# A change to a kernel

A Trainium2 kernel in Tile. Each change is traced through the code before it is run; then its result is given, and at the end why.

## The inputs

From the reference program:

~~~python
D_MODEL = 1024
BATCH = 1
SEQ = 256
DEPTH = 2
D_MIX = D_MODEL
HEAD_DIM = 64
A_HEADS = 6
A_DIM = A_HEADS * HEAD_DIM
IDX_HEADS = 4
IDX_DIM = 64
TOPK_MAX = 256
Q_BLOCK = 128
B_HEADS = 6
B_DK = 64
B_DV = 64
B_DIM = B_HEADS * B_DV
HGRN_CHUNK = 64
C_GROUPS = 4
C_DIM = D_MIX - A_DIM - B_DIM
C_GROUP_DIM = C_DIM // C_GROUPS
C_CHUNK = 128
ROPE_THETA = 10000.0
F_DENSE = 2816
N_EXPERTS = 8
TOP_K = 2
F_EXPERT = 3584
N_DENSE = (DEPTH + 1) // 2
N_MOE = DEPTH // 2
EPS = 1e-6
IN_WIDTHS = (A_DIM, HEAD_DIM, HEAD_DIM, IDX_HEADS * IDX_DIM, IDX_DIM, IDX_HEADS, B_HEADS * B_DK, B_HEADS * B_DK, B_HEADS * B_DV, B_HEADS * B_DV, 2 * C_DIM)
IN_DIM = sum(IN_WIDTHS)
N_MEM = 256
SC_WIDTH = D_MODEL // 2
SC_GROUPS = 8
CONV_K = 3
POOL_WIDTH = D_MODEL // 2
POOL_WINDOWS = (2, 4, 8, 16)
POOL_GROUP = POOL_WIDTH // len(POOL_WINDOWS)
EVEN_IN = 3 * SC_WIDTH + POOL_WIDTH
EVEN_MIX = SC_WIDTH + POOL_WIDTH
ML_HEADS = 4
ML_HEAD_DIM = 128
ML_WIDTH = ML_HEADS * ML_HEAD_DIM
def setup_inputs(seed=0):
    out = dict(first_inputs(seed))
    for name, value in second_inputs(seed + 1).items():
        if name != "x":
            out[name + "_2"] = value
    return out
def setup_inputs(seed=0):
    import zlib
    import numpy as np
    out = dict(_drawn_inputs(seed))
    spreads = {}
    factors = {'hgrn_out_norm': 4.284,
     'gmlp_vnorm_g': 5.027,
     'gmlp_vnorm_b': 3.792,
     'gmlp_b_s': 6.053,
     'norm_xattn_g_2': 8.0,
     'mem_norm_g_2': 5.849,
     'od_q_norm_g_2': 8.0,
     'od_kv_norm_g_2': 8.0,
     'od_ml_norm_g_2': 3.313}
    for name, (base, spread) in spreads.items():
        noise = np.random.default_rng([zlib.crc32(name.encode()), seed]).standard_normal(out[name].shape)
        drawn = base * np.exp(spread * noise) if base else spread * noise
        out[name] = __import__('jax').numpy.asarray(drawn.astype(out[name].dtype))
    for name, factor in factors.items():
        out[name] = (out[name] * factor).astype(out[name].dtype)
    return out
~~~

## The kernel

This version passes the check below. Parts that the changes do not touch are left out, as marked.

~~~python
import math
from contextlib import ExitStack
import concourse.bass as bass
import concourse.tile as tile
from concourse import mybir
from concourse.masks import make_identity
F32 = mybir.dt.float32
F32R = mybir.dt.float32r
I32 = mybir.dt.int32
U32 = mybir.dt.uint32
AF = mybir.ActivationFunctionType
OP = mybir.AluOpType
AX = mybir.AxisListType
P = 128
D = 1024
T = 256
EPS = 1e-6
NEG = -1.0e38
# ... lines 19 to 24 stand in the diff
        self.n = 0
        self.dbg = {}
    def pool(self, name, bufs=1, psum=False, ctx=None):
        kw = dict(space=bass.MemoryType.PSUM) if psum else {}
        return (ctx or self.ctx).enter_context(self.tc.tile_pool(name=name, bufs=bufs, **kw))
    def t(self, pool, shape, tag, dtype=F32, bufs=None):
        self.n += 1
        kw = {} if bufs is None else dict(bufs=bufs)
        return pool.tile(list(shape), dtype, name=f"{tag}_{self.n}", tag=tag, **kw)
    def c(self, shape, tag, dtype=F32):
        return self.t(self.cst, shape, tag, dtype)
    def acc(self, n=512):
        return self.t(self.psA, [P, 512], "acc")[:, :n]
    def ps(self):
        return self.t(self.psT, [P, 512], "ps")
    def dump(self, name, xs):
        if name in self.dbg:
            for b in range(2):
                self.nc.sync.dma_start(self.dbg[name][:, b, :], xs[b])
# ... lines 44 to 50 left out
    def raw(self, shape, dtype=F32):
# ... lines 52 to 57 left out
    def wsplit(self, r, nkt, n):
# ... lines 59 to 61 left out
        for k0 in range(0, nkt, step):
# ... lines 63 to 67 left out
            parts.append((wh, wl))
# ... lines 69 to 79 left out
        nc.tensor.matmul(ac, hi, wh, start=first, stop=False)
        nc.tensor.matmul(ac, hi, wl, start=False, stop=False)
        nc.tensor.matmul(ac, lo, wh, start=False, stop=last)
    def g_lin_a(self, acts, W, kts, n0, n, accs, done=None, kstep=None):
        kstep = kstep or max(1, min(kts, 2048 // n))
        for k0 in range(0, kts, kstep):
            nk = min(kstep, kts - k0)
            wt = self.wtile(W, k0, nk, n0, n)
            for i, ac in enumerate(accs):
                for k in range(nk):
                    self.mm3(ac, *acts(i, k0 + k), *wt(k), k0 + k == 0, k0 + k == kts - 1)
            yield
        if done:
            done(accs)
    def lin_a(self, *a, **k):
        for _ in self.g_lin_a(*a, **k):
            pass
    def g_lin_b(self, hh, hl, W, kts, n0, nft, cb):
        nc = self.nc
        per = max(1, min(2, 2048 // (kts * P)))
        for f0 in range(0, nft, per):
            nf = min(per, nft - f0)
            acc = self.acc()
            wt = self.wtile(W, 0, kts, n0 + f0 * P, nf * P)
            for f in range(nf):
                ac = acc[:, f * T:(f + 1) * T]
# ... lines 106 to 110 left out
            for f in range(nf):
                cb(f0 + f, acc[:, f * T:(f + 1) * T])
            yield
    def lin_b(self, *a):
        for _ in self.g_lin_b(*a):
            pass
    def down(self, acts, W, kts, nb, done, tail=1, hook=None, order=None):
        accs = [[self.acc() for _ in range(2)] for _ in range(nb)]
        starts = list(order or range(0, kts, 2))
        begin, end = starts[0], starts[-1] + 1
        head, rest = starts[:-tail], starts[-tail:]
        def mms(b, k, w):
            hi, lo = acts(b, k)
            for h in range(2):
                sl = slice(h * 512, (h + 1) * 512)
                self.mm3(accs[b][h], hi, lo, w[0][:, sl], w[1][:, sl], k == begin, k == end)
        for k0 in head:
            wt = self.wtile(W, k0, 2, 0, D)
            for k in range(2):
                for b in range(nb):
                    mms(b, k0 + k, wt(k))
            if hook:
                hook(k0)
        wts = [(k0, self.wtile(W, k0, 2, 0, D)) for k0 in rest]
        for b in range(nb):
            for k0, wt in wts:
                for k in range(2):
                    mms(b, k0 + k, wt(k))
        for b in range(nb):
            done(b, accs[b])
    def weave(self, *gens):
        live = [[g, n, 0.0] for g, n in gens]
        while live:
            for item in list(live):
                g, n, due = item
                item[2] = due + n
                while item[2] >= 1.0:
                    item[2] -= 1.0
                    if next(g, self) is self:
                        live.remove(item)
                        break
# ... lines 152 to 156 left out
    def to_T(self, src, n, hi, lo):
        for g in range(0, n, 4):
            m = min(4, n - g)
            pt = self.ps()
            for q in range(m):
                self.transpose(pt[:, q * P:(q + 1) * P], src[:, (g + q) * P:(g + q + 1) * P], P)
            v = pt[:, :m * P].rearrange("p (a b) -> p a b", b=P)
            self.split(v, hi[:, g:g + m, :], lo[:, g:g + m, :])
# ... lines 165 to 171 left out
    def rstd(self, x, d, own="", junk=None):
# ... lines 173 to 175 left out
        j0, j1 = junk or [self.t(self.sm, [P, 512], "junk", bufs=2)[:, :h] for _ in range(2)]
# ... lines 177 to 198 left out
    def norm_T(self, xs, gcol, shcol=None, full=None, n=8, pools=None, tags=("hTh", "hTl"), known=(None, None), own="", junk=None):
        nc = self.nc
        if full is None:
            hh, hl = (self.t(p, [P, n, T], t, F32R) for p, t in zip(pools or (self.io, self.io), tags))
        rss = []
        for b, x in enumerate(xs):
# ... lines 205 to 227 left out
            rss.append(self.norm_block(x, n, put, known[b], own, junk))
# ... lines 229 to 231 left out
    def tok(self, hh, hl):
        return lambda i, kt: (hh[:, kt, i * P:(i + 1) * P], hl[:, kt, i * P:(i + 1) * P])
    def resid(self, b, accs, gb=None):
        nc = self.nc
        for h, acc in enumerate(accs):
            xs = self.x[b][:, h * 512:(h + 1) * 512]
            if gb is None:
                nc.vector.tensor_tensor(xs, xs, acc, op=OP.add)
            else:
                tmp = self.t(self.sm, [P, 512], "junk", bufs=2)
                nc.vector.tensor_tensor(tmp, acc, gb[:, h * 512:(h + 1) * 512], op=OP.mult)
# ... lines 243 to 247 left out
    def columns(self, tag, items):
        nc = self.nc
        rows = sum(n for _, _, n in items)
        with ExitStack() as ctx:
            r = self.t(self.pool("rows" + tag, 1, ctx=ctx), [rows, P], "rows")
# ... lines 253 to 289 left out
    def load_x(self):
        self.x = []
        for b in range(2):
            x = self.t(self.io, [P, D], f"x{b}")
            self.nc.sync.dma_start(x, self.a["x"][0, b * P:(b + 1) * P, :])
            self.x.append(x)
# ... lines 296 to 349 left out
    def _sin(self, ang, h, turn, out):
# ... lines 351 to 358 left out
        for _ in range(4):
# ... lines 360 to 370 left out
        ap, bufs, abufs = self.adap
        ac = self.t(ap, [P, D], "ada", bufs=abufs)
# ... lines 373 to 392 left out
    def ada_first(self):
        sh, sc, gs = (self.c([P, 8], t + "00") for t in ("sh", "sc", "gs"))
        for _ in self.g_ada(0, 1, sc):
            pass
        for _ in self.g_ada(0, 0, sh):
# ... lines 398 to 400 left out
    def g_ada_norm(self, l, j):
# ... lines 402 to 405 left out
        yield from self.g_ada(l, j + 1, sc)
        g = self.cols["g_ffn" if j else "g_mix"][:, l * 8:l * 8 + 8]
        nc.vector.scalar_tensor_tensor(gs, sc, 1.0, g, op0=OP.add, op1=OP.mult)
        yield from self.g_ada(l, j, sh)
        self.mod[l, j] = (sh, gs)
    def g_ada_gate(self, l, j):
        gb = self.t(self.gates[j], [P, D], f"gb{j}")
        yield from self.g_ada(l, j, gb)
        self.mod[l, j] = gb
    def side_step(self):
        while self.side:
# ... lines 417 to 419 left out
    def side_flush(self):
        while self.side:
# ... lines 422 to 430 left out
    def g_attend(self, pool, j, nh, dv, logits, scale, bias, v, tag, res, halves=1, pb=1):
        nc = self.nc
        nb = j + 1
        S = nb * P
        mx = self.t(pool, [P, nh], tag + "mx", bufs=2)
        sm = self.t(pool, [P, nh], tag + "sm", bufs=2)
        nm = self.t(pool, [P, nh], tag + "nm", bufs=2)
        rs = self.t(pool, [P, nh], tag + "rs", bufs=2)
        p = self.t(pool, [P, nh, T], tag + "p", bufs=pb)
        per = 512 // S
        lists = [list(range(q, nh, halves)) for q in range(halves)]
        groups = [g[i:i + per] for i in range(0, nh, per) for g in lists if g[i:i + per]]
        for grp in groups:
            pt = self.ps()
            for i, h in enumerate(grp):
                v_ = pt[:, i * S:(i + 1) * S]
                logits(h, v_)
                nc.vector.tensor_tensor_reduce(p[:, h, :S], v_, bias, scale, -3.0e38, OP.add, OP.max, mx[:, h:h + 1])
                nc.vector.tensor_scalar(nm[:, h:h + 1], mx[:, h:h + 1], -1.0, None, op0=OP.mult)
                nc.scalar.activation(p[:, h, :S], p[:, h, :S], AF.Exp, bias=nm[:, h:h + 1], accum_out=sm[:, h:h + 1])
            yield
        o = self.ps()
        jobs = [(h, s) for g in groups for h in g for s in range(nb)]
        pend = None
        def finish(grp, pT):
            for q, (h, s) in enumerate(grp):
                nc.tensor.matmul(o[:, h * dv:(h + 1) * dv], pT[:, q, :], v(h, s), start=s == 0, stop=s == nb - 1)
        for g in range(0, len(jobs), 4):
            grp = jobs[g:g + 4]
            pt = self.ps()
            for q, (h, s) in enumerate(grp):
                self.transpose(pt[:, q * P:(q + 1) * P], p[:, h, s * P:(s + 1) * P], P)
            pT = self.t(pool, [P, 4, P], tag + "pT", bufs=2)
            w = len(grp) * P
            nc.scalar.activation(pT.rearrange("p a b -> p (a b)")[:, :w], pt[:, :w], AF.Copy)
            yield
            if pend:
                finish(*pend)
            pend = (grp, pT)
        finish(*pend)
        nc.vector.reciprocal(rs, sm)
        res.extend([o, rs])
    def scaled(self, pool, o, rs, nh, dv, tag, bufs=None):
        r = self.t(pool, [P, nh, dv], tag, bufs=bufs)
        self.nc.vector.tensor_tensor(r, o[:, :nh * dv].rearrange("p (h d) -> p h d", d=dv),
                                     rs[:, :, None].to_broadcast([P, nh, dv]), op=OP.mult)
        return r.rearrange("p h d -> p (h d)")
    def g_dsa(self, pool, st):
        nc = self.nc
        cs, sn = self.rope["A"]
        while not st.get("a2"):
            yield
        accs2 = st["a2"]
        vS = self.t(pool, [P, 2, 64], "dv")
# ... lines 485 to 487 left out
        for b in range(2):
            qk = self.t(pool, [P, 14, 64], "dp", bufs=2)
            qks.append(qk)
# ... lines 491 to 504 left out
        st["dsi"] = (qkT, iw, vS)
        while not st.get("a1"):
            yield
        accs1 = st["a1"]
        for b in range(2):
            s1 = accs1[b][:, :448].rearrange("p (h d) -> p h d", d=64)
            self.rope_apply(s1, qks[b][:, 0:7, :], cs[:, b, :], sn[:, b, :], 7, 32, pool, "drt")
            nc.scalar.activation(vS[:, b, :], accs1[b][:, 448:512], AF.Copy)
# ... lines 513 to 518 left out
    def g_dsa_block(self, pool, j, st):
        nc = self.nc
        while not st.get("dsi"):
            yield
        qkT, iw, vS = st["dsi"]
        S = (j + 1) * P
        score = self.t(pool, [P, T], "dsc", bufs=2)
        pts = []
        for h in range(4):
            bp = 64 * (h % 2)
            if h < 2:
                pts.append(self.ps())
            v = pts[h % 2][:, (h // 2) * S:(h // 2 + 1) * S]
            nc.tensor.matmul(v, qkT[bp:bp + 64, 4 + h // 2, j * P:(j + 1) * P], qkT[bp:bp + 64, 6, :S], start=True, stop=True)
            if h == 0:
                nc.vector.tensor_scalar(score[:, :S], v, 0.0, iw[:, j, 0:1], op0=OP.max, op1=OP.mult)
            else:
                rl = self.t(pool, [P, T], "drl", bufs=2)
                nc.scalar.activation(rl[:, :S], v, AF.Relu)
                nc.vector.scalar_tensor_tensor(score[:, :S], rl[:, :S], iw[:, j, h:h + 1], score[:, :S], op0=OP.mult, op1=OP.add)
        nc.gpsimd.affine_select(score[:, j * P:S], score[:, j * P:S], [[-1, P]], OP.is_ge, NEG, base=0, channel_multiplier=1)
# ... lines 540 to 543 left out
        for r in range(8):
            nc.vector.max(m8, src[:, :S])
            nc.vector.match_replace(w[:, :S], m8, src[:, :S], REPL)
# ... lines 547 to 550 left out
        nc.vector.tensor_scalar(bias[:, :S], w[:, :S], -2.0e38, BIG, op0=OP.is_gt, op1=OP.mult)
        if j == 0:
            nc.gpsimd.affine_select(bias[:, :S], bias[:, :S], [[-1, P]], OP.is_ge, BIG, base=0, channel_multiplier=1)
        def logits(h, ps, j=j, S=S):
            bp = 64 * (h % 2)
            nc.tensor.matmul(ps, qkT[bp:bp + 64, h // 2, j * P:(j + 1) * P], qkT[bp:bp + 64, 3, :S], start=True, stop=True)
        while not st.get("dsa"):
            yield
        res = []
        yield from self.g_attend(pool, j, 6, 64, logits, 0.125, bias[:, :S], lambda h, s: vS[:, s, :], "d", res, halves=2, pb=2)
        ao = self.scaled(pool, *res, 6, 64, "dao", 2)
        yield
        while not st.get("proj"):
            yield
        self.to_T(ao, 3, st["mh"][:, 0:3, j * P:(j + 1) * P], st["ml"][:, 0:3, j * P:(j + 1) * P])
# ... lines 566 to 582 left out
    def g_hgrn(self, pool, l, st):
        nc = self.nc
        while not st.get("f"):
            yield
        qT, fT, vS, sg = st["qT"], st["fT"], st["v"], st["sg"]
# ... lines 588 to 620 left out
        at = self.t(pool, [P, 12, 64], "hat")
# ... lines 622 to 632 left out
        def factors(j):
# ... lines 634 to 644 left out
            nc.vector.tensor_tensor(v(M)[:, :, L:], v(M)[:, :, L:], v(qT)[:, :, L:], op=OP.mult)
            return M
        while not st.get("fq"):
# ... lines 648 to 650 left out
        products(kk, qT, lambda c0, pv: nc.vector.tensor_tensor(at[:, c0:c0 + 6, :], pv, idb, op=OP.mult))
# ... lines 652 to 673 left out
        while not st.get("i"):
            yield
        bos = []
        for b in range(2):
            o = self.ps()
            for h in range(6):
                ov = slice(h * 64, (h + 1) * 64)
                c = h % 2 * 6 + b * 3 + h // 2
                if b:
                    nc.tensor.matmul(o[:, ov], a01[:, h % 2 * 3 + h // 2, :], vS[:, 0, ov], start=True, stop=False)
                nc.tensor.matmul(o[:64, ov], at[:64, c, :], vS[:64, b, ov], start=not b, stop=True)
                nc.tensor.matmul(o[64:, ov], x2[:, c, :], vS[:, b, ov], start=not b, stop=True)
            yield
            bos.append(self.headnorm(pool, o, 6, 64, "hn", "hM", ("hq", "hLB")[b], (3, None)))
            yield
        while not st.get("proj"):
            yield
        for b, bo in enumerate(bos):
            nc.vector.tensor_tensor(bo, bo, sg[:, b, :], op=OP.mult)
            yield
            self.to_T(bo, 3, st["mh"][:, 3:6, b * P:(b + 1) * P], st["ml"][:, 3:6, b * P:(b + 1) * P])
            yield
    def headnorm(self, pool, o, nh, d, tag, sqtag, otag, bufs=(2, 2)):
# ... lines 697 to 702 left out
        return self.scaled(pool, o, rs, nh, d, otag, bufs[1])
    def g_gmlp(self, pool, l, st):
# ... lines 705 to 716 left out
        while not st.get("cuv"):
            yield
        uvs = []
        for b in range(2):
            uv = self.t(pool, [P, 512], "guv", bufs=2)
            nc.scalar.activation(uv, st["cuv"][b], AF.Gelu)
            uvs.append(uv)
        yield
        cos = []
        for b in range(2):
# ... lines 727 to 744 left out
            cos.append(co)
            yield
        while not st.get("proj"):
            yield
        for b, co in enumerate(cos):
            self.to_T(co, 2, st["mh"][:, 6:8, b * P:(b + 1) * P], st["ml"][:, 6:8, b * P:(b + 1) * P])
            yield
    def mixer_a(self, l, side):
        nc, a = self.nc, self.a
        sh1, gs1 = self.mod[l, 0]
        W = a["w_in"][l]
        hh, hl = self.norm_T(self.x, gs1, sh1)
        with ExitStack() as ctx:
            pool = self.pool(f"mixA{l}", 1, ctx=ctx)
            acts = self.tok(hh, hl)
            st = {}
            st["qT"] = qT = self.t(pool, [P, 3, T], "hq")
            st["fT"] = fT = self.t(pool, [P, 3, T], "hf")
            st["v"] = vS = self.t(pool, [P, 2, 384], "hv")
            st["sg"] = sg = self.t(pool, [P, 2, 384], "hsg")
            def stream():
                a2 = [self.acc(324) for _ in range(2)]
                yield from self.g_lin_a(acts, W, 8, 512, 324, a2, kstep=4)
                st["a2"] = a2
                yield from self.g_lin_b(hh, hl, W, 8, 1220, 3, lambda f, ps: nc.scalar.activation(fT[:, f, :], ps, AF.Copy))
                st["f"] = True
                yield from self.g_lin_b(hh, hl, W, 8, 836, 3, lambda f, ps: nc.scalar.activation(qT[:, f, :], ps, AF.Copy))
                st["fq"] = True
                a1 = [self.acc(512) for _ in range(2)]
                yield from self.g_lin_a(acts, W, 8, 0, 512, a1)
                st["a1"] = a1
                cuv = [self.acc(512) for _ in range(2)]
                yield from self.g_lin_a(acts, W, 8, 2372, 512, cuv)
                st["cuv"] = cuv
                ai = [self.acc(384) for _ in range(2)]
                yield from self.g_lin_a(acts, W, 8, 1604, 384, ai, kstep=4)
                for b in range(2):
                    nc.vector.tensor_copy(vS[:, b, :], ai[b])
                st["i"] = True
                on = self.bcast(pool, a["hgrn_out_norm"][l], 64, "hon")
                ag = [self.acc(384) for _ in range(2)]
                yield from self.g_lin_a(acts, W, 8, 1988, 384, ag, kstep=4)
                for b in range(2):
                    nc.scalar.activation(sg[:, b, :], ag[b], AF.Silu)
                    v = sg[:, b, :].rearrange("p (h d) -> p h d", d=64)
                    nc.vector.tensor_tensor(v, v, on[:, None, :].to_broadcast([P, 6, 64]), op=OP.mult)
                st["mh"] = self.t(self.io, [P, 8, T], "hTh", F32R)
                st["ml"] = self.t(self.io, [P, 8, T], "hTl", F32R)
                st["proj"] = True
            def sides():
                for g in side:
                    yield from g
            with ExitStack() as dctx:
                dp = self.pool(f"dsa{l}", 1, ctx=dctx)
                gp = self.pool(f"gmlp{l}", 1, ctx=dctx)
                self.weave(*zip((stream(), self.g_dsa(dp, st), self.g_dsa_block(dp, 1, st), self.g_dsa_block(dp, 0, st),
                                 self.g_hgrn(pool, l, st), self.g_gmlp(gp, l, st), sides()), TURNS))
            g1 = self.mod[l, 2]
            self.down(self.tok(st["mh"], st["ml"]), a["w_out"][l], 8, 2, lambda b, ac: self.resid(b, ac, g1), order=(6, 0, 2, 4))
    def ffn(self, hh, hl, Wg, g0, Wu, u0, F, Wd, done):
        nc = self.nc
        with ExitStack() as ctx:
            pool = self.pool(f"ffn{self.n}", 1, ctx=ctx)
            acts = self.tok(hh, hl)
            aT = []
            pend = None
            def turn(s, th, tl, m):
                for b in range(2):
                    self.to_T(s[b], m, th[:, :, b * P:(b + 1) * P], tl[:, :, b * P:(b + 1) * P])
            for f0 in range(0, F, 512):
                n = min(512, F - f0)
                m = n // P
                ag = [self.acc(n) for _ in range(2)]
                for _ in self.g_lin_a(acts, Wg, 8, g0 + f0, n, ag, kstep=4):
# ... lines 819 to 821 left out
                s = [self.t(pool, [P, 512], "fs", bufs=4) for _ in range(2)]
                for b in range(2):
                    nc.scalar.activation(s[b][:, :n], ag[b], AF.Silu)
                au = [self.acc(n) for _ in range(2)]
                for _ in self.g_lin_a(acts, Wu, 8, u0 + f0, n, au, kstep=4):
# ... lines 827 to 831 left out
                aT.append((th, tl))
# ... lines 833 to 840 left out
            self.down(fa, Wd, F // P, 2, done, hook=hook)
    def ffn_a(self):
# ... lines 843 to 846 left out
        def done(b, ac):
            self.side_flush()
            self.resid(b, ac, self.mod[0, 5])
        self.ffn(hh, hl, a["ffn_w_gate"][0], 0, a["ffn_w_up"][0], 0, 2816, a["ffn_w_down"][0], done)
    def moe(self):
# ... lines 852 to 855 left out
        mctx = ExitStack()
        more = self.pool("raw2", 4, ctx=mctx)
        pool = self.pool("moe", 1, ctx=mctx)
# ... lines 859 to 866 left out
        self.ethp = self.pool("eth", 1, ctx=mctx)
# ... lines 868 to 895 left out
        mctx.close()
    def moe_start(self, pool, kv, sh, gs):
        for _ in self.g_route(sh, gs):
            pass
        for _ in self.g_prep(pool, 0, sh, gs):
            pass
        for _ in range(2):
            next(kv, None)
    def g_route(self, sh, gs):
        nc = self.nc
        G, slot = self.rt[:, :, 0:8], self.rt[:, :, 8:16]
        with ExitStack() as ctx:
            rp = self.pool("route", 1, ctx=ctx)
# ... lines 909 to 955 left out
        on = self.t(pool, [P, 2, P], "ohn")
# ... lines 957 to 994 left out
    def expert(self, pool, e, sh, gs, tail, beside):
        nc, a = self.nc, self.a
        x32, xg, ohT, gate = self.prepped
        acts = lambda i, k: (xg[:, 0, k, :], xg[:, 1, k, :])
# ... lines 999 to 1001 left out
        for g in range(7):
            f0 = g * 512
            ag = self.acc()
            self.lin_a(acts, a["moe_w_gate"][0, e], 8, f0, 512, [ag])
            s = self.t(pool, [P, 512], "es", bufs=2)
            nc.scalar.activation(s, ag, AF.Silu)
            if pend:
                self.to_T(*pend)
            if g == 0 and tail:
                tail()
            au = self.acc()
            self.lin_a(acts, a["moe_w_up"][0, e], 8, f0, 512, [au])
# ... lines 1014 to 1017 left out
            aT.append((th, tl))
# ... lines 1019 to 1021 left out
        acc = []
# ... lines 1023 to 1025 left out
        def hook(k0):
            if k0 == 0:
                self.to_T(*pend)
            next(nxt, None)
        self.down(fa, a["moe_w_down"][0, e], 28, 1, lambda b, ac: acc.extend(ac), hook=hook)
        def rest():
            parts = []
            for h in range(2):
                ohi = self.t(pool, [P, 512], f"eoh{h}", F32R)
                olo = self.t(pool, [P, 512], f"eol{h}", F32R)
                self.split(acc[h], ohi, olo)
                parts.append((ohi, olo))
# ... lines 1038 to 1052 left out
    def overflow(self, pool, sh, gs, flag):
        with self.tc.If(flag > 0):
            for e in range(8):
                with ExitStack() as ctx:
                    for _ in self.g_prep(pool, e, sh, gs, P):
                        pass
                    self.expert_rest(pool, self.pool(f"over{e}", 3, ctx=ctx), e)
    def expert_rest(self, pool, wpool, e):
# ... lines 1061 to 1066 left out
        acts = []
        for f0 in range(0, 3584, 512):
            s = self.t(pool, [P, 512], "es", bufs=2)
            for up, W in enumerate((a["moe_w_gate"][0, e], a["moe_w_up"][0, e])):
                ac = self.acc()
# ... lines 1072 to 1082 left out
            acts.append(act)
        accs = [self.acc() for _ in range(2)]
        for k in range(28):
            for h in range(2):
                r = raw(a["moe_w_down"][0, e], k, h * 512)
                nc.tensor.matmul(accs[h], acts[k // 4][:, k % 4, :], r, start=k == 0, stop=k == 27)
# ... lines 1089 to 1096 left out
    def setup_b(self):
# ... lines 1098 to 1111 left out
        self.cb = [z[:, P:], z]
    def first_end(self, gb):
# ... lines 1114 to 1117 left out
        for b in range(2):
# ... lines 1119 to 1140 left out
            self.pre.append((xg, col(3)))
# ... lines 1142 to 1153 left out
    def even(self):
        nc, a = self.nc, self.a
        W = a["ev_w_in_2"][0]
        with ExitStack() as ctx:
            pool = self.pool("even", 1, ctx=ctx)
            xs, rss = zip(*self.pre) if self.pre else (self.x, (None, None))
            hh, hl = self.norm_T(xs, self.cols["mix2"][:, 0:8], pools=(pool, pool), known=rss)
            mh = self.t(pool, [P, 8, T], "mh", F32R)
            ml = self.t(pool, [P, 8, T], "ml", F32R)
# ... lines 1163 to 1184 left out
            for g0 in (0, 2):
# ... lines 1186 to 1188 left out
                for g in (g0, g0 + 1):
                    v, sc = pt[:, (g - g0) * T:(g - g0 + 1) * T], self.cols["psc"][:, g:g + 1]
                    nc.scalar.activation(mh[:, 4 + g, :], v, AF.Copy, scale=sc)
                    nc.vector.scalar_tensor_tensor(ml[:, 4 + g, :], v, sc, mh[:, 4 + g, :].bitcast(F32), op0=OP.mult, op1=OP.subtract)
# ... lines 1193 to 1200 left out
            def gate(f, ps):
                nc.vector.tensor_tensor(cv[:, f, :], cv[:, f, :], ps, op=OP.mult)
                self.split(cv[:, f, :], mh[:, f, :], ml[:, f, :])
            self.lin_b(hh, hl, W, 8, 0, 4, gate)
            self.down(self.tok(mh, ml), a["ev_w_out_2"][0], 8, 2, self.resid, order=(4, 6, 0, 2))
    def mem_kv(self, l, hpools, opool=None, htags=("hTh", "hTl"), otags=("kT", "kv")):
# ... lines 1207 to 1210 left out
        kT = self.t(opool, [P, 4, T], otags[0]) if opool else self.raw([P, 4, T])
        kv = kT.rearrange("p (a b) t -> p a (b t)", b=2)
        hh, hl = self.norm_T([m[:, b, :] for b in range(2)], self.cols["mem2"][:, l * 8:l * 8 + 8], pools=hpools, tags=htags, own="k", junk=(kv[:, 0, :], kv[:, 1, :]))
        yield
        W = a["xattn_wkv_2"][l]
        yield from self.g_lin_b(hh, hl, W, 8, 0, 4, lambda f, ps: nc.scalar.activation(kT[:, f, :], ps, AF.Copy))
        nc.gpsimd.dma_start(self.kvd[l][:, :1024], kT.rearrange("p h t -> p (h t)"))
        ac = [self.acc() for _ in range(2)]
        yield from self.g_lin_a(self.tok(hh, hl), W, 8, 512, 512, ac)
# ... lines 1220 to 1223 left out
    def xattn(self, l):
        nc, a = self.nc, self.a
        sc = 128 ** -0.5
        with ExitStack() as ctx:
            pool = self.pool(f"xat{l}", 1, ctx=ctx)
            kv = self.t(pool, [P, 2048], "xkv")
            nc.sync.dma_start(kv, self.kvd[l])
            kT = kv[:, :1024].rearrange("p (h t) -> p h t", t=T)
            v = kv[:, 1024:].rearrange("p (b n) -> p b n", n=512)
            hh, hl = self.norm_T(self.x, self.cols["xat2"][:, l * 8:l * 8 + 8])
            qT = self.t(pool, [P, 4, T], "xq")
            mh = self.t(pool, [P, 4, T], "mh", F32R)
            ml = self.t(pool, [P, 4, T], "ml", F32R)
# ... lines 1237 to 1240 left out
            def scores(h, ps):
                nc.scalar.activation(qT[:, h, :], ps, AF.Copy)
                pt = self.ps()
                for b in range(2):
                    nc.tensor.matmul(pt[:, b * T:(b + 1) * T], qT[:, h, b * P:(b + 1) * P], kT[:, h, :], start=True, stop=True)
# ... lines 1246 to 1258 left out
            for h in range(4):
# ... lines 1260 to 1262 left out
                        i = 2 * h + b
                        nc.tensor.matmul(pt[:, s * T + b * P:s * T + (b + 1) * P], p[:, i, s * P:(s + 1) * P], dgs[i], start=True, stop=True)
                pT = self.t(pool, [P, 2, T], "xpT", bufs=4)
                nc.scalar.activation(pT.rearrange("p a b -> p (a b)"), pt, AF.Copy)
                pTs.append(pT)
            for h in range(4):
                po = self.ps()
                for s in range(2):
                    nc.tensor.matmul(po[:, :T], v[:, s, h * P:(h + 1) * P], pTs[h][:, s, :], start=s == 0, stop=s == 1)
                self.split(po[:, :T], mh[:, h, :], ml[:, h, :])
            self.down(self.tok(mh, ml), a["xattn_wo_2"][l], 4, 2, self.resid)
    def ffn_b(self, l):
        a = self.a
        hh, hl = self.norm_T(self.x, self.cols["ffn2"][:, l * 8:l * 8 + 8])
        W = a["ffn_w_gate_up_2"][l]
        self.ffn(hh, hl, W, 0, W, 2816, 2816, a["ffn_w_down_2"][l], self.resid)
    def odd(self):
        nc, a = self.nc, self.a
        hh, hl = self.norm_T(self.x, self.cols["mix2"][:, 8:16])
        acts = self.tok(hh, hl)
# ... lines 1283 to 1307 stand in the diff
                yield from self.g_lin_a(acts, W, 8, 1024, 512, ac)
                for b in range(2):
                    nc.vector.tensor_copy(va[:, b, :, :P], ac[b].rearrange("p (h d) -> p h d", d=P))
                st["qkv"] = True
                ac = [self.acc() for _ in range(2)]
                yield from self.g_lin_a(acts, W, 8, 1536, 512, ac)
                for b in range(2):
                    nc.scalar.activation(so[:, b, :], ac[b], AF.Sigmoid)
# ... lines 1316 to 1333 stand in the diff
        pt = self.ps()
        for b in range(2):
            for q in range(2):
                self.transpose(pt[0:4, q * T + b * P:q * T + (b + 1) * P], g8[:, b, q * 4:q * 4 + 4], P)
        ifT = self.t(pool, [4, 2, T], "mif")
        nc.vector.tensor_copy(ifT.rearrange("p a b -> p (a b)"), pt[0:4, :])
        ls = self.logsig(ifT[:, 1, :], [4, T], pool, "mls")
        yield
        B = self.t(pool, [4, T], "mB")
        nc.vector.tensor_tensor_scan(B, self.ones[0:4, :], ls, 0.0, OP.mult, OP.add)
        c = self.t(pool, [4, T], "mc")
        nc.vector.tensor_tensor(c, ifT[:, 0, :], B, op=OP.subtract)
        M = self.t(pool, [4, T], "mM")
        nc.vector.tensor_tensor_scan(M, self.ones[0:4, :], c, 0.0, OP.mult, OP.max)
        bm = self.t(pool, [4, T], "mls" + "e")
        nc.vector.tensor_tensor(bm, B, M, op=OP.add)
        yield
        pt = self.ps()
        for b in range(2):
            self.transpose(pt[:, b * 4:b * 4 + 4], c[:, b * P:(b + 1) * P], 4)
            self.transpose(pt[:, 8 + b * 4:12 + b * 4], bm[:, b * P:(b + 1) * P], 4)
        cc = self.t(pool, [P, 2, 4], "mcc")
        nc.vector.tensor_copy(cc, pt[:, 0:8].rearrange("p (b h) -> p b h", h=4))
        fl = self.t(pool, [P, 2, 4], "mfl")
        nc.scalar.activation(fl, pt[:, 8:16].rearrange("p (b h) -> p b h", h=4), AF.Exp, scale=-1.0)
# ... lines 1359 to 1364 stand in the diff
        den = self.t(pool, [P, 2, 4], "mden")
        for h in range(4):
            pm = self.ps()
            sel = self.ident[0:4, h:h + 1].to_broadcast([4, P])
            nc.tensor.matmul(pm[:, :T], sel, M, start=True, stop=True)
            pk = self.ps()
            w = self.t(pool, [P, 2, T], "mw", bufs=2)
            for s in range(2):
                t0 = s * P
                wv = w[:, s, t0:]
                nc.vector.tensor_scalar(wv, pm[:, t0:T], cc[:, s, h:h + 1], 0.0, op0=OP.subtract, op1=OP.max)
                nc.scalar.activation(wv, wv, AF.Exp, scale=-1.0)
                nc.gpsimd.tensor_tensor(w[:, s, t0:t0 + P], w[:, s, t0:t0 + P], self.tri_le, op=OP.mult)
                kq = pk[:, s * T + t0:(s + 1) * T]
                nc.tensor.matmul(kq, kT[:, h, s * P:(s + 1) * P], qT[:, h, t0:], start=True, stop=True)
                nc.vector.scalar_tensor_tensor(wv, kq, 128 ** -0.5, wv, op0=OP.mult, op1=OP.mult)
            yield
            po = self.ps()
            for b in range(2):
                ov = po[:, b * 130:b * 130 + 129]
                for s in range(b + 1):
                    nc.tensor.matmul(ov, w[:, s, b * P:(b + 1) * P], va[:, s, h, :129], start=s == 0, stop=s == b)
            pv = po[:, :260].rearrange("p (b d) -> p b d", d=130)
# ... lines 1388 to 1393 stand in the diff
            nb = num[:, b]
            nc.vector.tensor_tensor(nb, nb, den[:, b, :, None].to_broadcast([P, 4, P]), op=OP.mult)
            nv = nb.rearrange("p h d -> p (h d)")
            nc.vector.tensor_tensor(nv, nv, so[:, b, :], op=OP.mult)
            ho = self.headnorm(apool, nv, 4, P, "mn", "mnsq", "mno")
            yield
            pt = self.ps()
            for q in range(4):
                self.transpose(pt[:, q * P:(q + 1) * P], ho[:, q * P:(q + 1) * P], P)
            for q in range(4):
                v, gcol = pt[:, q * P:(q + 1) * P], self.cols["mln"][:, q:q + 1]
                hi, lo = st["mh"][:, q, b * P:(b + 1) * P], st["ml"][:, q, b * P:(b + 1) * P]
                nc.scalar.activation(hi, v, AF.Copy, scale=gcol)
                nc.vector.scalar_tensor_tensor(lo, v, gcol, hi.bitcast(F32), op0=OP.mult, op1=OP.subtract)
            yield
    def g_mla_front(self, pool, fpool, gq, gk, st):
        nc, a = self.nc, self.a
        cs, sn = self.rope["B"]
        qT = self.t(pool, [96, 8, T], "aqT")
        kT = self.t(pool, [96, 8, T], "akT")
# ... lines 1414 to 1419 stand in the diff
        yield
        kh, kl = self.norm_T([gk[:, b, 0:256] for b in range(2)], self.cols["kvn"], n=2, pools=(pool, pool), tags=("lkh", "lkl"))
        yield
        qa = self.t(pool, [P, 2, 8, 96], "aq")
        for n in range(2):
            ac = [self.acc(384) for _ in range(2)]
            yield from self.g_lin_a(self.tok(qh, ql), a["od_w_uq_2"][0], 3, n * 384, 384, ac, kstep=3)
            for b in range(2):
                sv = ac[b].rearrange("p (h d) -> p h d", d=96)
                dv = qa[:, b, n * 4:n * 4 + 4, :]
                nc.scalar.activation(dv[:, :, :64], sv[:, :, :64], AF.Copy)
                self.rope_apply(sv[:, :, 64:], dv[:, :, 64:], cs[:, b, :], sn[:, b, :], 4, 16, pool, "art2")
        ka = self.t(pool, [P, 2, 8, 96], "ak")
        for n in range(2):
            ac = [self.acc() for _ in range(2)]
            yield from self.g_lin_a(self.tok(kh, kl), a["od_w_ukv_2"][0], 2, n * 512, 512, ac, kstep=2)
            for b in range(2):
                sv = ac[b].rearrange("p (h d) -> p h d", d=P)
                nc.scalar.activation(ka[:, b, n * 4:n * 4 + 4, :64], sv[:, :, :64], AF.Copy)
                nc.vector.tensor_copy(vS[:, b, n * 4:n * 4 + 4, :], sv[:, :, 64:])
        for b in range(2):
            nc.vector.tensor_copy(ka[:, b, :, 64:], kr[:, b, :][:, None, :].to_broadcast([P, 8, 32]))
        yield
        for src, dst in ((qa, qT), (ka, kT)):
            for b in range(2):
                for h0 in (0, 4):
                    pt = self.ps()
                    for q in range(4):
                        self.transpose(pt[:96, q * P:(q + 1) * P], src[:, b, h0 + q, :], P)
                    nc.scalar.activation(dst[:, h0:h0 + 4, b * P:(b + 1) * P], pt[:96, :].rearrange("p (a b) -> p a b", b=P), AF.Copy)
                    yield
# ... lines 1451 to 1465 stand in the diff
        on = lambda s: s in stages
        self.mod, self.side, self.pre, self.ends, self.second = {}, [], None, on("E"), on("J")
        self.setup()
        self.dram = self.ctx.enter_context(self.tc.tile_pool(name="dram", bufs=1, space=bass.MemoryType.DRAM))
        gctx = ExitStack()
        actx = ExitStack()
        gates5 = self.pool("gates5", 1, ctx=gctx)
        adap = self.pool("adaw", 1, ctx=actx)
        self.gates = {5: gates5, 2: self.pool("gates2", 1, ctx=actx)}
        self.kvd = {}
        with ExitStack() as kctx:
            self.tmp = self.pool("tmp", 1, ctx=kctx)
            self.tables()
            self.constants_a()
            kp = self.pool("kv0", 1, ctx=kctx)
            self.adap = (self.pool("ada0", 1, ctx=kctx), 11, 2)
            if on("G"):
                kv = self.mem_kv(0, (kp, kp), kp)
                next(kv)
                self.load_x()
                for _ in kv:
# ... lines 1487 to 1492 left out
        need = lambda *g: [None for x in g for _ in x]
# ... lines 1494 to 1506 left out
        if on("D"):
            if not on("C"):
                need(self.g_ada_norm(1, 3), self.g_ada_gate(1, 5))
            actx.close()
# ... lines 1511 to 1513 left out
        else:
            actx.close()
# ... lines 1516 to 1520 left out
        for s, f in (("F", self.even), ("G", lambda: self.xattn(0)), ("H", lambda: self.ffn_b(0)),
# ... lines 1522 to 1525 left out
            if s == "F":
                gctx.close()
# ... lines 1528 to 1530 left out
def body(tc, a, out, stages=None, dbg=None):
    with ExitStack() as ctx:
        b = Body(ctx, tc, a, out)
        b.dbg = dbg or {}
        b.run(*([stages] if stages else []))
_INS = ['x', 'c', 'positions', 'w_ada', 'b_ada', 'g_norm_mix', 'g_norm_ffn', 'w_in', 'w_out', 'hgrn_lb_logits',
# ... lines 1537 to 1541 left out
        'od_kv_norm_g_2', 'od_w_uq_2', 'od_w_ukv_2', 'od_w_out_2', 'final_norm_g_2']
# ... lines 1543 to 1547 left out
def kernel(**inputs):
# ... lines 1549 to 1551 left out
    from concourse import mybir as _mybir
    from concourse.bass_utils import run_bass_kernel_spmd as _run
# ... lines 1554 to 1566 left out
~~~

## The check

Each version is built for the chip and then run in the instruction-level simulator with its race detector on. The run must end, and the outputs must be finite and agree with the reference within bounds. A version can fail by a data race, a semaphore race, a deadlock, NaN or inf, wrong values, a read of memory that it has not written, or a refusal by the build. The simulator fills memory that was never written with NaN and refuses most reads of bytes that still belong to an earlier tile. Tile gives a tile its slot at its first write; tiles of one tag take their slots in the order in which the code first writes them, while other ready work may be reordered; a deadlock over slots is found when the kernel is built.

## Change 1, to the kernel above

~~~diff
--- before.py
+++ after.py
@@ -19,6 +19,8 @@
 REPL = -3.0e38
 BIG = -1.0e30
 TURNS = (1, 2, 1, 0.5, 1, 1, 0.5)
+TURNS2 = (1, 1, 2, 1, 1)
+ORD2 = (4, 6, 0, 2)
 class Body:
     def __init__(self, ctx, tc, a, out):
         self.ctx, self.tc, self.nc, self.a, self.out = ctx, tc, tc.nc, a, out
@@ -1283,25 +1285,27 @@
         W = a["od_w_in_2"][0]
         with ExitStack() as ctx:
             pool = self.pool("odd", 1, ctx=ctx)
-            fctx = ExitStack()
-            fpool = self.pool("mlaf", 1, ctx=fctx)
-            gq = self.t(fpool, [P, 2, 392], "gq")
-            ac = [self.acc(392) for _ in range(2)]
-            self.lin_a(acts, W, 8, 2048, 392, ac, kstep=4)
-            for b in range(2):
-                nc.vector.tensor_copy(gq[:, b, :], ac[b])
-            gk = self.t(fpool, [P, 2, 288], "gk")
-            ac = [self.acc(288) for _ in range(2)]
-            self.lin_a(acts, W, 8, 2440, 288, ac, kstep=4)
-            for b in range(2):
-                nc.vector.tensor_copy(gk[:, b, :], ac[b])
+            fpool = self.pool("mlaf", 1, ctx=ctx)
+            apool = self.pool("matt", 1, ctx=ctx)
             st = {}
+            st["gq"] = gq = self.t(fpool, [P, 2, 392], "gq")
+            st["gk"] = gk = self.t(fpool, [P, 2, 288], "gk")
             st["kT"] = kT = self.t(pool, [P, 4, T], "mk")
             st["qT"] = qT = self.t(pool, [P, 4, T], "mq")
             st["va"] = va = self.t(pool, [P, 2, 4, 130], "mv")
             st["so"] = so = self.t(pool, [P, 2, 512], "mo")
             nc.gpsimd.memset(va, 1.0)
             def stream():
+                ac = [self.acc(392) for _ in range(2)]
+                yield from self.g_lin_a(acts, W, 8, 2048, 392, ac, kstep=4)
+                for b in range(2):
+                    nc.vector.tensor_copy(gq[:, b, :], ac[b])
+                st["lq"] = True
+                ac = [self.acc(288) for _ in range(2)]
+                yield from self.g_lin_a(acts, W, 8, 2440, 288, ac, kstep=4)
+                for b in range(2):
+                    nc.vector.tensor_copy(gk[:, b, :], ac[b])
+                st["lk"] = True
                 yield from self.g_lin_b(hh, hl, W, 8, 512, 4, lambda f, ps: nc.scalar.activation(kT[:, f, :], ps, AF.Copy))
                 yield from self.g_lin_b(hh, hl, W, 8, 0, 4, lambda f, ps: nc.scalar.activation(qT[:, f, :], ps, AF.Copy))
                 ac = [self.acc() for _ in range(2)]
@@ -1316,18 +1320,14 @@
                 st["mh"] = self.t(self.io, [P, 8, T], "hTh", F32R)
                 st["ml"] = self.t(self.io, [P, 8, T], "hTl", F32R)
                 st["proj"] = True
-            s = stream()
-            front = self.g_mla_front(pool, fpool, gq, gk, st)
-            gates = self.g_ml_gates(pool, gq, st)
-            self.weave((gates, 1), (front, 2), (s, 1))
-            fctx.close()
-            with ExitStack() as actx:
-                apool = self.pool("matt", 1, ctx=actx)
-                self.weave((self.g_mla(apool, st), 1), (self.g_mlstm(pool, apool, st), 1))
-            self.down(self.tok(st["mh"], st["ml"]), a["od_w_out_2"][0], 8, 2, self.resid, order=(4, 6, 0, 2))
+            self.weave(*zip((stream(), self.g_ml_gates(pool, gq, st), self.g_mla_front(pool, fpool, gq, gk, st),
+                             self.g_mla(apool, st), self.g_mlstm(pool, apool, st)), TURNS2))
+            self.down(self.tok(st["mh"], st["ml"]), a["od_w_out_2"][0], 8, 2, self.resid, order=ORD2)
     def g_ml_gates(self, pool, gq, st):
         nc, a = self.nc, self.a
         gb = self.bcast(pool, a["od_gate_bias_2"][0], 8, "mgb")
+        while not st.get("lq"):
+            yield
         g8 = self.t(pool, [P, 2, 8], "mg8")
         nc.vector.tensor_tensor(g8, gq[:, :, 0:8], gb[:, None, :].to_broadcast([P, 2, 8]), op=OP.add)
         yield
@@ -1359,6 +1359,8 @@
         st["gates"] = (cc, fl, M)
     def g_mlstm(self, pool, apool, st):
         nc = self.nc
+        while not (st.get("gates") and st.get("qkv")):
+            yield
         cc, fl, M = st["gates"]
         qT, kT, va, so = st["qT"], st["kT"], st["va"], st["so"]
         num = self.t(pool, [P, 2, 4, P], "mnum")
@@ -1388,6 +1390,8 @@
             nc.scalar.activation(num[:, :, h, :], pv[:, :, :P], AF.Copy)
             nc.scalar.activation(den[:, :, h:h + 1], pv[:, :, P:P + 1], AF.Abs)
             yield
+        while not st.get("proj"):
+            yield
         nc.vector.tensor_tensor(den, den, fl, op=OP.max)
         nc.vector.reciprocal(den, den)
         for b in range(2):
@@ -1414,6 +1418,8 @@
         vS = self.t(pool, [P, 2, 8, 64], "av")
         pool = fpool
         kr = self.t(pool, [P, 2, 32], "akr")
+        while not st.get("lk"):
+            yield
         for b in range(2):
             self.rope_apply(gk[:, b, 256:288][:, None, :], kr[:, b, :][:, None, :], cs[:, b, :], sn[:, b, :], 1, 16, pool, "art")
         qh, ql = self.norm_T([gq[:, b, 8:392] for b in range(2)], self.cols["qn"], n=3, pools=(pool, pool), tags=("lqh", "lql"))
@@ -1451,15 +1457,21 @@
         st["mla"] = (qT, kT, vS)
     def g_mla(self, pool, st):
         nc = self.nc
+        while not st.get("mla"):
+            yield
         qT, kT, vS = st["mla"]
+        aos = []
         for j in (1, 0):
             S = (j + 1) * P
             def logits(h, ps, j=j, S=S):
                 nc.tensor.matmul(ps, qT[:, h, j * P:(j + 1) * P], kT[:, h, :S], start=True, stop=True)
             res = []
             yield from self.g_attend(pool, j, 8, 64, logits, 96 ** -0.5, self.cb[j], lambda h, s: vS[:, s, h, :], "a", res)
-            ao = self.scaled(pool, *res, 8, 64, "aao")
-            yield
+            aos.append((j, self.scaled(pool, *res, 8, 64, "aao", 2)))
+            yield
+        while not st.get("proj"):
+            yield
+        for j, ao in aos:
             self.to_T(ao, 4, st["mh"][:, 4:8, j * P:(j + 1) * P], st["ml"][:, 4:8, j * P:(j + 1) * P])
             yield
     def run(self, stages="ABCDEFGHIJK"):
~~~

### Trace

1. Hunks in order.
 - H1: new tuples `TURNS2` (five entries) and `ORD2`.
 - H2 (`odd`): `mlaf` stays open until the end of `ctx`, and `matt` opens beside it. The two latent projections (392 and 288 columns) move into `stream()`, raising `lq` and `lk`.
 - H3: two weaves become one of five generators; `down` takes `ORD2`.
 - H4: gates wait on `lq`.
 - H5: `g_mlstm` waits on `gates` and `qkv`.
 - H6: it waits on `proj` before the normalised tail.
 - H7: the front waits on `lk`.
 - H8: `g_mla` waits on `mla`, keeps both `aao` tiles (bufs 2), then waits on `proj` before `to_T`.

2. H1 and `down`. `ORD2 = (4, 6, 0, 2)` equals the old literal, so `begin` is 4 and `end` is 3. The `start` flag falls on k=4 and `stop` on k=3, each once per accumulator. The k set is 4..7, 0..3, and nothing is skipped. `TURNS2` pairs as stream 1, gates 1, front 2, mla 1, mlstm 1; `zip` of five with five drops no generator.

3. Can the weave spin for ever during the trace? Stream contains no flag loop. It raises `lq`, `lk`, `qkv`, `proj` in turn and ends. Gates need only `lq`, front only `lk`, mla needs `mla` (front's last line) and `proj`, mlstm needs `gates`, `qkv`, `proj`. The flag graph has no cycle, so each `while not st.get(...)` ends.

4. First rounds by hand. Round 1: stream takes two acc tiles for 392 columns and runs k 0..3; gates issue `bcast` and yield; front allocates `aqT`, `akT`, `av`, `akr`, then yields twice at `lk`; mla and mlstm yield. Round 2: k 4..7. Round 3: both `tensor_copy(gq[:, b, :], ac[b])`, `lq` set, 288 begins. Gates then read `gq[:, :, 0:8]`. Round 4: k 4..7 of 288. Round 5: `gk` copied, `lk` set, first `g_lin_b` trip. Front runs its rope on `gk[:, b, 256:288]`, `norm_T` on `gq[:, b, 8:392]`, yields, then `norm_T` on `gk[:, b, 0:256]`. All of those bytes have a writer traced earlier, and Tile orders the reads after it.

5. Is the acc tag exhausted? Front holds two accumulators over a yield in `g_lin_a(... kstep=3)`: matmuls, yield, then the reads. That is round 6 for `od_w_uq_2` (n=0, then n=1) and round 7 for `od_w_ukv_2`. Stream in those rounds is in `g_lin_b`, with `per = min(2, 2048 // 1024) = 2` and one acc per trip, read by `cb` before the yield. Live count is 2 + 1 = 3. Even beside a stream pair it would be 4. `down` with `nb` 2 allocates `accs = [[self.acc() for _ in range(2)] for _ in range(nb)]`, four live at once, so the tag has at least four slots. It does not run out.

6. Is the `ps` tag exhausted, giving a slot deadlock? What lives over a yield is `o` of `g_attend`, first written in `finish` and last read in `scaled`: one tile, since j=1 and j=0 run one after the other. mlstm writes `pm` and `pk` and reads both before its yield, and `po` likewise. Front's transposes are copied out by `nc.scalar.activation(dst...` before the yield, as are the gates'. The largest count is `o`, `pm`, `pk`: three. That pair of generators already met in the old second weave. Adding front or gates adds no tile held over a yield.

7. mlstm's inputs. `qkv` comes after the `kT` and `qT` activations and the copies into `va[:, b, :, :P]`; the memset supplies column 128, which `va[:, s, h, :129]` reads. `st["gates"] = (cc, fl, M)` precedes the read, since the subscript now stands below the wait. `so` is read in the tail only; the Sigmoid writes precede `st["proj"] = True`. The test on `gates` sees a non-empty tuple, not a tile, so its truth value is plain.

8. `hTh` and `hTl`: could the new `mh` wait on `hh` while `hh` waits on something behind it? Slots go at first write. The first writes to `st["mh"]` are the `to_T` in mla and the `hi` activation in mlstm, both now behind `proj`. The last reads of `hh` and `hl` are stream's 1536-column matmuls, traced before `proj`. So the release never stands behind a waiter. mla may finish its attention before or after `proj`; both orders hold.

9. H8 slots. `aao` has two buffers and exactly two tiles: j=1 written, j=0 written, then both read. With one buffer the second write, which stands before the first read, would have to wait for the first tile's reads; the new `2` argument prevents this. `scaled(self, pool, o, rs, nh, dv, tag, bufs=None)` takes it in the right position. `amx`, `asm`, `anm`, `ars` have two each. `ap` has one, and block 1's last transposes precede block 0's first reduce in the code, so that rotates. The loop unpacks `(j, ao)`, so j=1 goes to columns 128..255 and j=0 to 0..127, the old places. `logits` binds `j=j, S=S`.

10. mlstm's tail uses `apool` tags `mnsq` and `mno`, two buffers each, disjoint from the `a...` tags. `mno` is written and transposed within each b. `den` and `num` are fully written for four heads before the tail. Moving the tail behind `proj` changes no value.

11. Space. `mlaf` and `matt` formerly took the same bytes in turn. Per partition `mlaf` holds `gq` 3136, `gk` 2304, `akr` 256, `lqh/lql` 6144, `lkh/lkl` 4096, `aq` 6144, `ak` 6144: 28224 plus rope scratch. `matt` holds `ap` 8192, `apT` 4096, `aao` 4096, `mno` 4096, `mnsq` perhaps 4096, small ones: about 24 KiB. So `odd` grows by roughly that much. The visible `odd` pool is about 55 KiB, giving some 108 KiB for the phase. The constant pool, raw and split weight pools are left out, so the total cannot be formed. For comparison, `ffn` alone takes about 56 KiB, and the mixer carries three pools plus `adaw` and `gates2`, all gone by here: `actx.close()` and `gctx.close()` precede. The Trainium skill's page on SBUF puts usable space near 208 KiB. No printed line shows an overflow, but this is the largest open point.

12. New operands and engines. The moved copies are VectorE reads of PSUM into fp32 SBUF, one PSUM input each, as the Trainium skill's PSUM page allows. The 392 and 288 fp32 outputs fit a 2 KiB bank (1568 and 1152 bytes). No GpSimd instruction gains a PSUM operand.

13. Weighing. Flags, slot counts, first writes and index places hold in every trip followed. The riskiest new access is the write to `st["mh"]` out of the single weave, closed by `while not st.get("proj")` in both consumers. The remaining doubt is the 24 KiB growth, which would show as a refusal by the build. The forecast is a pass.

Verdict before the run: it passes the check (chance of passing: 81 in 100).

### Result

The version passed the check.

## Why change 1 passed

A near version deadlocked:

~~~text
DeadlockException: Deadlock detected!
Tile ap_5678_23394 (needed by I-23397, InstCustomDveAnt from kernel.py::450) is waiting for a slot of tag 'ap' of pool 'matt' (bufs=1); all of that tag's slots are held by ap_5672_23380.
Tile wh_5744_23740 (needed by I-23742, InstActivation from kernel.py::68) is waiting for a slot of tag 'wh' of pool 'wh' (bufs=4); all of that tag's slots are held by wh_5734_23672, wh_5736_23676, wh_5739_23706, wh_5741_23710.
Tile raw_5818_24122 (needed by I-24123, InstDMACopy from kernel.py::51) is waiting for a slot of tag 'raw' of pool 'raw' (bufs=4); all of that tag's slots are held by raw_5743_23738, raw_5748_23772, raw_5779_23901, raw_5791_23986.
[cut]
~~~

From that version to this one:

~~~diff
--- before.py
+++ after.py
@@ -20,5 +20,5 @@
 BIG = -1.0e30
 TURNS = (1, 2, 1, 0.5, 1, 1, 0.5)
-TURNS2 = (1, 1, 2, 1, 1, 1)
+TURNS2 = (1, 1, 2, 1, 1)
 ORD2 = (4, 6, 0, 2)
 class Body:
@@ -1322,5 +1322,5 @@
                 st["proj"] = True
             self.weave(*zip((stream(), self.g_ml_gates(pool, gq, st), self.g_mla_front(pool, fpool, gq, gk, st),
-                             self.g_mla(apool, 1, st), self.g_mla(apool, 0, st), self.g_mlstm(pool, apool, st)), TURNS2))
+                             self.g_mla(apool, st), self.g_mlstm(pool, apool, st)), TURNS2))
             self.down(self.tok(st["mh"], st["ml"]), a["od_w_out_2"][0], 8, 2, self.resid, order=ORD2)
     def g_ml_gates(self, pool, gq, st):
@@ -1456,20 +1456,23 @@
                     yield
         st["mla"] = (qT, kT, vS)
-    def g_mla(self, pool, j, st):
+    def g_mla(self, pool, st):
         nc = self.nc
         while not st.get("mla"):
             yield
         qT, kT, vS = st["mla"]
-        S = (j + 1) * P
-        def logits(h, ps):
-            nc.tensor.matmul(ps, qT[:, h, j * P:(j + 1) * P], kT[:, h, :S], start=True, stop=True)
-        res = []
-        yield from self.g_attend(pool, j, 8, 64, logits, 96 ** -0.5, self.cb[j], lambda h, s: vS[:, s, h, :], "a", res)
-        ao = self.scaled(pool, *res, 8, 64, "aao")
-        yield
+        aos = []
+        for j in (1, 0):
+            S = (j + 1) * P
+            def logits(h, ps, j=j, S=S):
+                nc.tensor.matmul(ps, qT[:, h, j * P:(j + 1) * P], kT[:, h, :S], start=True, stop=True)
+            res = []
+            yield from self.g_attend(pool, j, 8, 64, logits, 96 ** -0.5, self.cb[j], lambda h, s: vS[:, s, h, :], "a", res)
+            aos.append((j, self.scaled(pool, *res, 8, 64, "aao", 2)))
+            yield
         while not st.get("proj"):
             yield
-        self.to_T(ao, 4, st["mh"][:, 4:8, j * P:(j + 1) * P], st["ml"][:, 4:8, j * P:(j + 1) * P])
-        yield
+        for j, ao in aos:
+            self.to_T(ao, 4, st["mh"][:, 4:8, j * P:(j + 1) * P], st["ml"][:, 4:8, j * P:(j + 1) * P])
+            yield
     def run(self, stages="ABCDEFGHIJK"):
         on = lambda s: s in stages
~~~

The place most easily broken is the attention tile `p`, tag `ap` in `matt`. `g_mla` leaves `pb` at its default, so `p = self.t(pool, [P, nh, T], tag + "p", bufs=pb)` has one slot. That slot is freed only after the last transpose reading `p`.

`for j in (1, 0):` around `yield from self.g_attend(...)` keeps it right. Block 1 is issued through its last transpose before block 0's first `tensor_tensor_reduce` asks for the slot.

The near version put `self.g_mla(apool, 1, st), self.g_mla(apool, 0, st)` into one weave. There block 0's first group is issued after block 1's first group, with most of block 1's work still to come. The message shows this: `ap_5678_23394` waits for the slot that `ap_5672_23380` holds, with bufs=1.

The printed part names no blocked tile of block 1, but the code closes the cycle. Block 1 has four score groups of two heads and block 0 has two groups of four, and the two generators take turns, so block 0's first transposes write a `ps` tile before block 1's fourth group writes its own. Those transposes read block 0's `p`, which has no slot, and tiles of one tag are first written in code order, so block 1 cannot finish and free its `p`. The waits on `wh` and `raw` are likely downstream.

The rule is Tile's, from the section on the check and the message: a slot is taken at first write, in code order within a tag. `"aao", 2` covers the two outputs held until the `to_T` loop after both blocks; the near version had one slot there, and the printed part of its message does not name `aao`.

On a chip. No chip run of this version is shown, and a pass in the simulator leaves that open.

The trace in hindsight. The forecast was right. Step 9 decided it: "block 1's last transposes precede block 0's first reduce in the code, so that rotates" is exactly the order that the near version lost. Steps 5 and 6 are supported by the printed yields; the `ps` slot count is left out.

Step 11 has one false number: "The visible `odd` pool is about 55 KiB". The printed tiles sum to about 51 KiB, so "some 108 KiB" becomes about 103 KiB. Its totals of 28224 bytes for `mlaf` and about 24 KiB for `matt` recount correctly. Its 56 KiB for `ffn` rests partly on left-out lines, as does step 10's `mnsq` count.

The pass settles the open space doubt: the pools fit when built.

To carry over. When generators sharing a pool are woven together, check each single-slot tag: if the later tile's first write is issued before the earlier tile's last read, that read must not depend on work that waits for the later tile, as block 1's did in the near version through the `ps` tag. Running the blocks in turn inside one generator, as `for j in (1, 0):` does, issues that read before the write.
